# Several transformer layers: attention, gated FFN, convolution, gated mixer, cross-attention, expert lookup

A Trainium2 kernel in raw Bass, and a series of changes to it. Each change is traced through the code, then its result is given.

The kernel runs a stack of layers on 256 tokens of width 1024, with the residual kept in `h`. Weight chunks listed in `STREAM` are loaded by `fetch` into three `raw` slots, and `split` divides each chunk into a rounded part `wH` and a remainder `wL`, so that three matmuls stand for one fp32 product. Matmuls accumulate in eight PSUM banks, and the Scalar and Vector engines read the banks out and do the norms, softmaxes and selections. A call through a `Lane` that signals returns a semaphore and a count; later calls wait on such tokens, `free[b]` holds the tokens that a bank's next writer waits on, and `done[n]` that of a chunk's last matmul. Generators such as `att_fill` and `route` place independent work between the steps of a latency-bound loop.

## The inputs

The reference program's inputs, by name, type and shape:

~~~text
x: float32 [1, 256, 1024]
attn_w_qkv: float32 [1, 1024, 3072]
attn_w_o: float32 [1, 1024, 1024]
attn_lambda_q1: float32 [1, 64]
attn_lambda_k1: float32 [1, 64]
attn_lambda_q2: float32 [1, 64]
attn_lambda_k2: float32 [1, 64]
attn_subln_g: float32 [1, 128]
conv_w_in: float32 [1, 1024, 3072]
conv_w: float32 [1, 3, 1024]
conv_w_out: float32 [1, 1024, 1024]
ffn_w_gate: float32 [2, 1024, 2816]
ffn_w_up: float32 [2, 1024, 2816]
ffn_w_down: float32 [2, 2816, 1024]
ln1_g: float32 [2, 1024]
ln1_b: float32 [2, 1024]
ln2_g: float32 [2, 1024]
ln2_b: float32 [2, 1024]
mem_2: float32 [1, 256, 1024]
mix_norm_g_2: float32 [1, 1024]
w_in_2: float32 [1, 1024, 3592]
conv_w_2: float32 [1, 4, 1024]
conv_b_2: float32 [1, 1024]
igate_b_2: float32 [1, 4]
fgate_b_2: float32 [1, 4]
mlstm_norm_g_2: float32 [1, 512]
sb_norm_g_2: float32 [1, 512]
w_out_2: float32 [1, 1024, 1024]
xattn_norm_g_2: float32 [1, 1024]
mem_norm_g_2: float32 [1, 1024]
xattn_wq_2: float32 [1, 1024, 1024]
xattn_wkv_2: float32 [1, 1024, 2048]
xattn_wo_2: float32 [1, 1024, 1024]
ffn_norm_g_2: float32 [1, 1024]
peer_wq_2: float32 [1, 1024, 2048]
peer_subkeys_2: float32 [1, 8, 2, 128, 128]
peer_u_2: float32 [1, 16384, 1024]
peer_v_2: float32 [1, 16384, 1024]
final_norm_g_2: float32 [1024]
~~~

## The kernel

This version passes the check below. Parts that the changes do not touch are left out, as marked.

~~~python
import numpy as np
import concourse.bass as bass
from concourse import mybir
from concourse.alu_op_type import AluOpType as ALU
F32 = mybir.dt.float32
BF16 = mybir.dt.bfloat16
F32R = mybir.dt.float32r
U32 = mybir.dt.uint32
ACT = mybir.ActivationFunctionType
AX = mybir.AxisListType.X
P = 128
D = 1024
KT = D // P
S = 256
FT = 22
CW = 2048
NR = 3
NS = 3
NG = 3
UW = 1024
UR = 4
US = 3
GB = 4
NA = 3
ALPHA = 4.0 ** 0.25
LAM0 = 0.2
BASE = 16512
GAINS = ["mem", "ln1g0", "ln1b0", "ln2g0", "ln2b0", "ln1g1", "ln1b1", "ln2g1", "ln2b1",
         "mix", "heads", "xattn", "ffn"]
FEED = (2, 2, 2, 2, 2, 2, 1, 1, 1, 1, 1, 1, 1, 1, 1, 1, 1, 1, 1, 1)
TAILS = (2, 2, 2)
MEMORY = [("xk", i) for i in range(4)] + [("xv", i) for i in range(4)]
M = (3, 4, 5, 6)
STREAM = ([("qkv", 2 * b + i) for b in (0, 2, 4, 1, 3, 5) for i in range(2)] + MEMORY[:M[0]]
          + [("wo", i) for i in range(4)] + MEMORY[M[0]:M[1]]
          + [("gu0", i) for i in range(FT)] + [("dn0", i) for i in range(FT // 2)] + MEMORY[M[1]:M[2]]
          + [("cin", i) for i in range(12)] + [("cout", i) for i in range(4)] + MEMORY[M[2]:M[3]]
          + [("gu1", i) for i in range(FT)] + [("dn1", i) for i in range(FT // 2)] + MEMORY[M[3]:]
          + [("win", i) for i in range(14)] + [("wout", i) for i in (2, 3, 0, 1)]
          + [("xq", i) for i in range(4)] + [("xo", i) for i in range(4)]
          + [("pq", i) for i in range(8)] + [("sk", 0)])
POOLED = ("xk", "xv", "wo", "xq", "xo")
SHARED = ("win", "wout")
HALVES = ("xk", "xv")
STEADY = ("gu0", "cin", "gu1", "pq")
CC = {"cos": (0, 256), "sin": (256, 256), "amask": (512, 512), "cmask": (1024, 512),
      "keep": (1536, 256), "sneg": (1792, 256), "tri": (2048, 128), "ones": (2176, 128)}
CWID = 2304
def flat(items):
    out = []
    for x in items:
        if x is None:
            continue
        if len(x) == 2 and isinstance(x[1], int):
            out.append(x)
        else:
            out += flat(x)
    return out
class Lane:
    def __init__(self, eng, sem, turn=False):
        self.eng, self.sem, self.count, self.seen, self.turn = eng, sem, 0, {}, turn
    def wait(self, *after):
        for sem, value in flat(after):
            if self.seen.get(sem.name, 0) < value:
                self.seen[sem.name] = value
                self.eng.wait_ge(sem, value)
    def __call__(self, fn, *after, sig=True):
        self.wait(after, [(self.sem, self.count - 1)] if self.turn else None)
        r = fn(self.eng)
        if not sig:
            return None
        r.then_inc(self.sem, 1)
        self.count += 1
        return (self.sem, self.count)
    def dma(self, fn, sem, total, *after):
        self.wait(after)
        fn(self.eng).then_inc(sem, 16)
        return (sem, total)
def build(nc, a, out, ctx):
    def sem(name):
        return ctx.enter_context(nc.semaphore(name))
    at = [BASE]
    def sb(name, shape, dt=F32, off=None):
        size = int(np.prod(shape[1:])) * (2 if dt == BF16 else 4)
        size = -(-size // 32) * 32
        if off is None:
            off = at[0]
            at[0] += size
        else:
            o = off[0]
            off[0] += size
            assert off[0] <= nc.sbuf_usable_end, (name, off[0], nc.sbuf_usable_end)
            off = o
        return nc.alloc_sbuf_tensor_at(name, list(shape), dt, offset=off)
    PE, AC, DV, GP, SP = (Lane(e, sem(n), t) for e, n, t in (
        (nc.tensor, "s_pe", False), (nc.scalar, "s_act", True), (nc.vector, "s_dve", True),
        (nc.gpsimd, "s_pool", False), (nc.sync, "s_sp", False)))
    banks = ctx.enter_context(nc.psum_tensor("banks", [P, 8, 512], F32))
    ps = [banks[:, i, :] for i in range(8)]
    free = [[] for _ in range(8)]
    raw = [sb(f"raw{i}", [P, CW]) for i in range(2)]
    xH = sb("xH", [P, KT, S], F32R)
    xL = sb("xL", [P, KT, S], F32R)
# ... lines 104 to 109 left out
    OX = at[0]
# ... lines 111 to 116 left out
    OV = at[0]
    s_raw = [sem(f"s_raw{i}") for i in range(NR)]
    s_gn = [sem(f"s_gn{i}") for i in range(NG)]
    s_x, s_id, s_cst, s_lam, s_sub, s_mem, s_cw, s_c4, s_gw, s_gb = (
        sem(n) for n in ("s_x0", "s_id", "s_cst", "s_lam", "s_sub", "s_mem", "s_cw", "s_c4", "s_gw", "s_gb"))
    s_out, s_hs, s_gl, s_x1, s_iota = sem("s_out"), sem("s_hs"), sem("s_gl"), sem("s_x1"), sem("s_iota")
    hs = nc.dram_tensor("h_scratch", [P, 2, D], F32).ap()
    gel = nc.dram_tensor("gelu_scratch", [P, P, S], F32).ap()
    id_t = SP.dma(lambda e: e.dma_start(ident[:, :], a["ident"]), s_id, 16)
    split_a, split_v, done, raw_t = {}, {}, {}, {}
    def fetch(n):
        if n >= len(STREAM):
            return
        name, i = STREAM[n]
        r = n % NR
        raw_t[n] = SP.dma(lambda e: e.dma_start(raw[r][:, :], a[name][i]), s_raw[r], 16 * (n // NR + 1),
                          split_a.get(n - NR), split_v.get(n - NR))
    nsplit = [0]
    def split(upto):
        while nsplit[0] < min(upto, len(STREAM)):
            n = nsplit[0]
            r, s = n % NR, n % NS
            name, i = STREAM[n]
            lane = GP if name in POOLED or (name == "qkv" and n >= 6) or (name in SHARED and n % 2) or (name in STEADY and i < NS) else DV
            split_a[n], split_v[n] = [], []
            parts = [slice(0, CW // 2), slice(CW // 2, CW)] if n == 0 or name in HALVES or (name in STEADY and i < 1) else [slice(0, CW)]
            for c in parts:
                split_a[n].append(AC(lambda e: e.activation(wH[s][:, c], raw[r][:, c], ACT.Copy), raw_t[n], done[n - NS] if n >= NS else None))
                split_v[n].append(lane(lambda e: e.tensor_tensor(wL[s][:, c], raw[r][:, c], wH[s][:, c].bitcast(F32), ALU.subtract),
                                       split_a[n], done[n - NS] if n >= NS else None))
            fetch(n + NR)
            nsplit[0] += 1
    nuse = [0]
    def take(name, i, ahead=NS):
        n = nuse[0]
        assert STREAM[n] == (name, i), (STREAM[n], name, i)
        nuse[0] += 1
        split(n + ahead)
        return n, wH[n % NS], wL[n % NS], [[split_a[n][i], split_v[n][i]] for i in (0, -1)]
    def ahead():
        split(nuse[0] + NS)
    gain_t, gain_use = {}, {}
    def load_gain(n):
        if n >= len(GAINS):
            return
        g = n % NG
        gain_t[n] = GP.dma(lambda e: e.dma_start(gn[g][:, :], a["gains"][n:n + 1, :].broadcast_to([P, D])),
                           s_gn[g], 16 * (n // NG + 1), gain_use.get(n - NG))
    def gain(name):
        n = GAINS.index(name)
        return gn[n % NG], gain_t[n]
    def gain_used(name, tok):
        n = GAINS.index(name)
        gain_use[n] = tok
        load_gain(n + NG)
    x_t = [SP.dma(lambda e, j=j: e.dma_start(h[:, j, :], a["x"][:, j, :]), (s_x, s_x1)[j], 16) for j in range(2)]
    for n in range(NR):
        fetch(n)
    GP.wait(raw_t[NR - 1])
    for n in range(NG):
        load_gain(n)
    def mm(o, l, r, start, stop, *after, sig=False):
        return PE(lambda e: e.matmul(o, l, r, start=start, stop=stop), *after, sig=sig)
    def transpose(o, i, *after, sig=False):
        k = i.shape[0]
        return PE(lambda e: e.transpose(o, i, ident[:k, :k]), *after, sig=sig)
    def whole(g):
        while True:
            try:
                next(g)
            except StopIteration as end:
                return end.value
    def cols(bank, off, H, L, wh, wl, wcol, after, xt):
        for k in range(KT):
            w0 = k * 256 + wcol
            o = ps[bank][:, off:off + S]
            mm(o, wh[:, w0:w0 + P], H[:, k, :], k == 0, False, xt[k // 4], after[k // 4], free[bank] if k == 0 else None)
            mm(o, wh[:, w0:w0 + P], L[:, k, :], False, False)
            t = mm(o, wl[:, w0:w0 + P], H[:, k, :], False, k == KT - 1, sig=k == KT - 1)
        return t
    def pair_cols(name, c, bank, H, L, xt):
        idx, wh, wl, wt = take(name, c)
        cols(bank, 0, H, L, wh, wl, 0, wt, xt)
        yield
        t = cols(bank, S, H, L, wh, wl, P, wt, xt)
        done[idx] = t
        return t
    def rows(name, order, H, L, after, tail=1):
        order = list(order)
        n = len(order) - tail
        def piece(c, w_, t, kk, begin, end, sig):
            idx, wh, wl, wt = w_
            k = 2 * c + kk
            ts = slice(t * P, t * P + P)
            for part_, (l, w) in enumerate(((H, wh), (H, wl), (L, wh))):
                for e in range(2):
                    b = 2 * t + e
                    w0 = kk * D + e * 512
                    first, last = begin and part_ == 0, end and part_ == 2
                    tok = mm(ps[b][:, :], l[:, k, ts], w[:, w0:w0 + 512], first, last, after[c], wt[kk], free[b] if first else None,
                             sig=last or (sig and part_ == 2 and e == 1))
                    if last:
                        free[b] = [tok]
            return tok
        for i, c in enumerate(order[:n]):
            w_ = take(name, c)
            for kk in range(2):
                for t in range(2):
                    tok = piece(c, w_, t, kk, i == 0 and kk == 0, False, kk == 1 and t == 1)
                if kk == 0:
                    yield
            done[w_[0]] = tok
            yield
        ws = [take(name, c, NS - i) for i, c in enumerate(order[n:])]
        for t in range(2):
            for i, (c, w_) in enumerate(zip(order[n:], ws)):
                for kk in range(2):
                    end = i == tail - 1 and kk == 1
                    tok = piece(c, w_, t, kk, n == 0 and i == 0 and kk == 0, end, t == 1 and kk == 1)
                if t == 1:
                    done[w_[0]] = tok
            if t == 0:
                yield
        return [free[b][0] for b in range(4)]
# ... lines 241 to 260 left out
    def part(dH, dL, src, *after):
        t1 = AC(lambda e: e.activation(dH, src, ACT.Copy), after)
        t2 = DV(lambda e: e.tensor_tensor(dL, src, dH.bitcast(F32), ALU.subtract), t1, after)
        return [t1, t2]
# ... lines 265 to 276 left out
    def turn(nat, toks, H, L):
        return [list(x) for x in zip(*(turn_half(nat, j, toks[j], H, L) for j in range(2)))]
# ... lines 279 to 285 left out
    def warm(fn):
        AC(lambda e: e.activation(lamv[:, 7:8], ident[:, 0:1], fn), id_t, (AC.sem, AC.count))
    def root(dst, src, mul, e, after):
        t = AC(lambda eng: eng.activation(src, src, ACT.Sqrt, scale=mul, bias=eps[:, e:e + 1]), after, eps_t)
        return lambda: DV(lambda eng: eng.reciprocal(dst, src), t)
    junk_t = [None]
    def square(src, bias, total, *after):
        if bias is None:
            junk_t[0] = AC(lambda e: e.activation(junk[:, :], src, ACT.Square, accum_out=total), after, junk_t[0])
        else:
            junk_t[0] = AC(lambda e: e.activation(junk[:, :], src, ACT.Square, bias=bias, accum_out=total), after, junk_t[0])
        return junk_t[0]
    def add_norm(banks_t, g, b, tmp, early=True, then=None):
        (gw, gt), (bw, bt) = gain(g), gain(b)
        half = [slice(0, 512), slice(512, D)]
        def add(j):
            t = []
            for e2 in range(2):
                hv = h[:, j, half[e2]]
                t.append(DV(lambda e: e.scalar_tensor_tensor(hv, hv, ALPHA, ps[2 * j + e2][:, :], ALU.mult, ALU.add,
                                                             accum_out=mv[:, j, e2:e2 + 1]), banks_t[2 * j + e2]))
                free[2 * j + e2] = [t[-1]]
            m = DV(lambda e: e.tensor_scalar(mv[:, j, 2:3], mv[:, j, 0:1], mv[:, j, 1:2], -1.0 / D, ALU.add, ALU.mult), t)
            return [t, m, square(h[:, j, :], mv[:, j, 2:3], rs[:, j, 0:1], m, t)]
        def scale(dst, j, after):
            return DV(lambda e: e.scalar_tensor_tensor(dst, h[:, j, :], mv[:, j, 2:3], gw[:, :], ALU.add, ALU.mult), after, gt)
        def shift(src, j, t, after):
            return [DV(lambda e, q=q: e.scalar_tensor_tensor(h[:, j, half[q]], src[:, half[q]], rs[:, j, 1:2], bw[:, half[q]], ALU.mult, ALU.add),
                       after, t, bt) for q in range(2)]
        s0 = add(0)
        a0 = scale(tmp[0], 0, s0[:2])
        r0 = root(rs[:, 0, 1:2], rs[:, 0, 0:1], 1.0 / D, 0, s0[2])
        if not early:
            s1 = add(1)
        res = [shift(tmp[0], 0, r0(), [a0, s0])]
        if then is not None:
            f0 = then(0, res[0])
        split(nuse[0] + 2)
        if early:
            s1 = add(1)
        r1 = root(rs[:, 1, 1:2], rs[:, 1, 0:1], 1.0 / D, 0, s1[2])
        a1 = scale(tmp[1], 1, s1[:2])
        n_t = [f0()] if then is not None else []
        res.append(shift(tmp[1], 1, r1(), [a1, s1]))
        if then is not None:
            n_t.append(then(1, res[1])())
        gain_used(g, res[1])
        gain_used(b, res[1])
        return (res, n_t) if then is not None else res
    def rms(src, j, toks, nat, g, after=None):
        gw, gt = gain(g)
        r = root(rs[:, j, 3:4], rs[:, j, 2:3], 1.0 / D, 1, square(src[:, j, :], None, rs[:, j, 2:3], toks))
        def rest():
            t = r()
            res = []
            for q in range(2):
                cs = slice(512 * q, 512 * q + 512)
                res.append(DV(lambda e: e.scalar_tensor_tensor(nat[:, j, cs], src[:, j, cs], rs[:, j, 3:4], gw[:, cs], ALU.mult, ALU.mult),
                              t, gt, toks, after))
            if j:
                gain_used(g, res)
            return res
        return rest
    def add_rms(banks_t, nat, g, after=None):
        sums, res = [], []
        for j in range(2):
            sums.append([])
            for e2 in range(2):
                k = 2 * j + e2
                hv = h[:, j, e2 * 512:e2 * 512 + 512]
                sums[j].append(DV(lambda e: e.tensor_tensor(hv, hv, ps[k][:, :], ALU.add), banks_t[k]))
                free[k] = [sums[j][-1]]
            res.append(rms(h, j, sums[j], nat, g, after))
        return sums, [f() for f in res]
# ... lines 360 to 363 left out
    OW = o[0]
    def const(name):
        c0, n = CC[name]
        return cst[:, c0:c0 + n]
    QK = sb("QK", [P, 2, 2048], off=o)
# ... lines 369 to 371 left out
    QT = sb("QT", [P, 8, S], off=o)
    nat2 = sb("nat2", [P, 2, D], off=[o[0]])
    KTt = sb("KT", [P, 8, S], off=o)
    V = sb("V", [P, 2, D], off=o)
# ... lines 376 to 379 left out
    AT = [sb(f"AT{i}", [P, 2, P], off=o) for i in range(2)]
# ... lines 381 to 432 left out
    def mem_chunk(bank):
# ... lines 434 to 458 left out
        return keep
    qkv_keep(0, 0, whole(blocks("qkv", 0, xH, xL, 0, xt)))
    t = DV(lambda e: e.tensor_tensor(lpr[:, :, :], lq[:, 0:2, :], lq[:, 2:4, :], ALU.mult), lam_t)
    t = DV(lambda e: e.reduce_sum(lamv[:, 0:2], lpr[:, :, :], AX), t)
# ... lines 463 to 466 left out
    mn_t = [f() for f in [rms(nat, j, mem_t, nat2, "mem") for j in range(2)]]
    qkv_keep(2, 2, whole(blocks("qkv", 4, xH, xL, 2, xt)))
    rope_q = rope(0, 0)
    mt += turn(nat2, mn_t, mH, mL)
    v0 = blocks("qkv", 8, xH, xL, 0, xt)
    next(v0)
    rope_k = rope(1, 0)
    qk_turn(0, 0, rope_q, 4)
    next(v0)
    qk_turn(1, 0, rope_k, 6)
    units = [(hd, j) for hd in range(8) for j in range(2)]
    at_p, use_p, AT_t, O_t, on_t, o_t = {}, {}, {}, {}, {}, {}
    def att_scores(u):
        hd, j = units[u]
        i, nk, q = u % 2, P * (j + 1), hd // 4
        dep = [T_t[0, j, q]] + [T_t[1, jj, q] for jj in range(j + 1)]
        for c in range(2):
            cs = slice(64 * c, 64 * c + 64)
            t = mm(ps[4 + c][:, 0:nk], QT[cs, hd, j * P:j * P + P], KTt[cs, hd, 0:nk], True, True,
                   dep, free[4 + c], sig=c == 1)
        sv = Sm[i][:, :, 0:nk]
        mk = const("amask")[:, j * S:j * S + nk].unsqueeze(1).broadcast_to([P, 2, nk])
        t = DV(lambda e: e.tensor_tensor(sv, banks[:, 4:6, 0:nk], mk, ALU.add), t, use_p.get(u - 2))
        free[4] = free[5] = [t]
        m = sm[i]
        t = DV(lambda e: e.tensor_reduce(m[:, 0:2], sv, AX, ALU.max, negate=True), t)
        ex = [AC(lambda e, c=c: e.activation(Sm[i][:, c, 0:nk], Sm[i][:, c, 0:nk], ACT.Exp, bias=m[:, c:c + 1],
                                             accum_out=m[:, 2 + c:3 + c]), t) for c in range(2)]
        t = DV(lambda e: e.reciprocal(m[:, 4:6], m[:, 2:4]), ex)
        t2 = DV(lambda e: e.tensor_scalar(m[:, 6:7], m[:, 5:6], lamv[:, 5:6], None, ALU.mult), t, nlam_t)
        t = DV(lambda e: e.tensor_scalar(Sm[i][:, 0, 0:nk], Sm[i][:, 0, 0:nk], m[:, 4:5], None, ALU.mult), t)
        at_p[u] = DV(lambda e: e.scalar_tensor_tensor(Am[i][:, 0:nk], Sm[i][:, 1, 0:nk], m[:, 6:7], Sm[i][:, 0, 0:nk],
                                                      ALU.mult, ALU.add), t, t2, use_p.get(u - 2))
    def att_turn(u):
        hd, j = units[u]
        b, i = 6 + u % 2, u % 2
        for k in range(j + 1):
            t = transpose(ps[b][:, k * P:k * P + P], Am[i][:, k * P:k * P + P], at_p[u], free[b], sig=k == j)
        use_p[u] = t
        AT_t[u] = AC(lambda e: e.activation(AT[i][:, 0:j + 1, :].rearrange("p a b -> p (a b)"), ps[b][:, 0:P * (j + 1)], ACT.Copy), t, O_t.get(u - 2))
    def att_out(u):
        hd, j = units[u]
        b, i, g, n = 6 + u % 2, u % 2, u // 4 % 2, u % 4
        ov = ps[b][:, S:S + P]
        for k in range(j + 1):
            t = mm(ov, AT[i][:, k, :], V[:, k, hd * P:hd * P + P], k == 0, k == j, AT_t[u], qk_t[4 + hd // 4, k], sig=k == j)
        t1 = AC(lambda e: e.activation(Og[g][:, n, :], ov, ACT.Copy), t, o_t.get(u // 4 - 2))
        t2 = AC(lambda e: e.activation(junk[:, 0:P], ov, ACT.Square, accum_out=ss[g][:, 0, n:n + 1]), t, junk_t[0], on_t.get(u // 4 - 2))
        junk_t[0] = t2
        O_t[u] = [t1, t2]
        free[b] = [t1, t2]
    def att_norm(g):
        s = ss[g % 2]
        t = root(s[:, 1, :], s[:, 0, :], 1.0 / P, 0, [O_t[u] for u in range(4 * g, 4 * g + 4)])()
        on_t[g] = [DV(lambda e, n=n: e.scalar_tensor_tensor(Og[g % 2][:, n, :], Og[g % 2][:, n, :], s[:, 1, n:n + 1], sub[:, :], ALU.mult, ALU.mult),
                      t, sub_t) for n in range(4)]
    def att_join(g, b):
        for n in range(4):
            t = transpose(ps[b][:, n * P:n * P + P], Og[g % 2][:, n, :], on_t[g], free[b], sig=n == 3)
        src = ps[b][:, :].rearrange("p (k t) -> p k t", k=2)
        o_t[g] = part(oH[:, 2 * g:2 * g + 2, :], oL[:, 2 * g:2 * g + 2, :], src, t, [T_t[x] for x in T_t])
        assert len(T_t) == 8
        free[b] = [o_t[g][1]]
    wo_t = []
    def att_fill():
# ... lines 532 to 539 left out
        qk_turn(0, 1, rq, 2)
        qkv_keep(3, 0, (yield from k1))
        rk = rope(1, 1)
        yield
        v1 = blocks("qkv", 10, xH, xL, 2, xt)
        yield next(v1)
        yield next(v1)
        qk_turn(1, 1, rk, 0)
        qkv_keep(5, 2, (yield from v1))
        yield
        for i in range(M[0]):
            (yield from mem_chunk(i % 2))()
            yield
        wo_t.extend((yield from rows("wo", range(4), oH, oL, o_t)))
    fill = att_fill()
    for u in range(20):
        if 2 <= u < 18:
            att_turn(u - 2)
        if u < 16:
            att_scores(u)
        if u >= 6 and u % 4 == 2:
            att_norm(u // 4 - 1)
        if u >= 7 and u % 4 == 3:
            att_join(u // 4 - 1, 6 + (u + 1) % 2)
        for _ in range(FEED[u]):
            next(fill)
        if 2 <= u < 18:
            att_out(u - 2)
    warm(ACT.Sqrt)
    for _ in fill:
        pass
    ln_t = add_norm(wo_t, "ln1g0", "ln1b0", [nat[:, 0, :], nat[:, 1, :]], False)
    o = [OW]
    fH = sb("fH", [P, FT, S], F32R, off=o)
    fL = sb("fL", [P, FT, S], F32R, off=o)
    tmp = [sb(f"tmp{i}", [P, D], off=[o[0] + 4096 * i]) for i in range(2)]
    tmp = [x[:, :] for x in tmp]
    sg = [sb(f"sg{i}", [P, S], off=o) for i in range(2)]
    fv = [sb(f"fv{i}", [P, S], off=o) for i in range(2)]
    o = [o[0] + 4096]
    def swiglu(layer, toks):
        f_t = []
        for f in range(FT):
            b, i = 4 + f % 4, f % 2
            if f == 0:
                tu, xt = turn_cols(f"gu{layer}", b, h, toks, xH, xL, M[1 + 2 * layer] - M[2 * layer])
            else:
                tu = whole(pair_cols(f"gu{layer}", f, b, xH, xL, xt))
            old = f_t[f - 2] if f >= 2 else None
            t1 = AC(lambda e: e.activation(sg[i][:, :], ps[b][:, 0:S], ACT.Silu), tu, old)
            t2 = DV(lambda e: e.tensor_tensor(fv[i][:, :], sg[i][:, :], ps[b][:, S:2 * S], ALU.mult), t1, old)
            free[b] = [t2]
            t3 = AC(lambda e: e.activation(fH[:, f, :], fv[i][:, :], ACT.Copy), t2)
            f_t.append([t3, DV(lambda e: e.tensor_tensor(fL[:, f, :], fv[i][:, :], fH[:, f, :].bitcast(F32), ALU.subtract), t3)])
        warm(ACT.Sqrt)
        return whole(rows(f"dn{layer}", range(FT // 2), fH, fL, [f_t[2 * c:2 * c + 2] for c in range(FT // 2)], TAILS[2 * layer]))
    ln_t = add_norm(swiglu(0, ln_t), "ln2g0", "ln2b0", tmp)
    o = [OW + 8192]
    yc = sb("yc", [P, KT, S], off=o)
    up = [sb(f"up{i}", [P, S + 2], off=o) for i in range(2)]
    cw = sb("cw", [P, KT, 3], off=o)
    cw_t = GP.dma(lambda e: e.dma_start(cw[:, :, :], a["convw"]), s_cw, 16, wo_t)
    pad_t = [DV(lambda e, i=i: e.memset(up[i][:, 0:2], 0.0)) for i in range(2)]
    y_t = []
    for c in range(8):
        b, i = 4 + c % 4, c % 2
        if c == 0:
            tu, xt = turn_cols("cin", b, h, ln_t, xH, xL, M[2] - M[1])
        else:
            tu = whole(pair_cols("cin", c, b, xH, xL, xt))
# ... lines 610 to 614 left out
        for q in (1, 2):
            t = DV(lambda e, q=q: e.scalar_tensor_tensor(yc[:, c, :], up[i][:, q:S + q], cw[:, c, q:q + 1], yc[:, c, :], ALU.mult, ALU.add), t)
        y_t.append(t)
    z_t = []
# ... lines 619 to 622 left out
            b, i = 4 + n % 4, n % 2
            tb = cols(b, 0, xH, xL, wh, wl, q * P, wt, xt)
            t2 = DV(lambda e: e.tensor_tensor(fv[i][:, :], yc[:, n, :], ps[b][:, 0:S], ALU.mult), tb, y_t[n], z_t[n - 2] if n >= 2 else None)
            free[b] = [t2]
            t3 = AC(lambda e: e.activation(fH[:, n, :], fv[i][:, :], ACT.Copy), t2)
            z_t.append([t3, DV(lambda e: e.tensor_tensor(fL[:, n, :], fv[i][:, :], fH[:, n, :].bitcast(F32), ALU.subtract), t3)])
        done[idx] = tb
    warm(ACT.Sqrt)
    ln_t = add_norm(whole(rows("cout", range(4), fH, fL, [z_t[2 * c:2 * c + 2] for c in range(4)], TAILS[1])), "ln1g1", "ln1b1", tmp)
    dn_t = swiglu(1, ln_t)
    o = [OW]
    ct = sb("ct", [P, 8, 5], off=o)
    gwt = sb("gwt", [P, KT, 8], off=o)
    gbt = sb("gbt", [4, 2], off=o)
    selt = sb("selt", [4, 4, P], off=o)
    qp = [sb(f"qp{i}", [P, 2, S + 3], off=o) for i in range(2)]
    xm = sb("xm", [P, 2, D], off=[o[0]])
    qm = sb("qm", [P, 8, S], off=[o[0]])
    qs = sb("qs", [P, 4, S], off=o)
# ... lines 642 to 650 left out
    PT = [sb(f"PT{i}", [P, 2, P], off=o) for i in range(2)]
# ... lines 652 to 657 left out
    mO = [sb(f"mO{i}", [P, 4, P], off=o) for i in range(2)]
    s8 = [sb(f"s8{i}", [P, 2, 8], off=o) for i in range(4)]
    eH = sb("eH", [P, KT, S], F32R, off=o)
    eL = sb("eL", [P, KT, S], F32R, off=o)
    c4_t = GP.dma(lambda e: e.dma_start(ct[:, :, :], a["conv4"]), s_c4, 16, dn_t)
    GP.dma(lambda e: e.dma_start(gwt[:, :, :], a["gatew"]), s_gw, 16, dn_t)
    GP.dma(lambda e: e.dma_start(gbt[:, :], a["gateb"]), s_gw, 32, dn_t)
    gw_t = GP.dma(lambda e: e.dma_start(selt[:, :, :], a["sel"]), s_gw, 48, dn_t)
    ln_t, n_t = add_norm(dn_t, "ln2g1", "ln2b1", tmp, then=lambda j, t: rms(h, j, t, xm, "mix", dn_t))
    pad_t = [DV(lambda e, i=i: e.memset(qp[i][:, :, 0:3], 0.0), dn_t) for i in range(2)]
    def gates_turn():
        for j in range(2):
            transpose(ps[7][:, 8 * j:8 * j + 4], gmm[:, j * P:j * P + P], t_mm, free[7])
            t = transpose(ps[7][:, 8 * j + 4:8 * j + 8], gng[:, j * P:j * P + P], t_ng, sig=True)
        gcv = ps[7][:, 0:16].rearrange("p (j a b) -> p j a b", j=2, a=2)
        t1 = DV(lambda e: e.tensor_scalar(gc[:, :, 0, :], gcv[:, :, 0, :], -1.0, None, ALU.mult), t)
        t2 = DV(lambda e: e.tensor_copy(gc[:, :, 1, :], gcv[:, :, 1, :]), t)
        free[7] = [t2]
        return [t1, t2]
    hg, hg_t = gain("heads")
    sq_t = {}
    def st_heads(w, c, t=None):
        b = 4 + 2 * w + c
        t = t or whole(pair_cols("win", 2 * w + c, b, xH, xL, xt))
        dst = (qs if w == 0 else ks)[:, 2 * c:2 * c + 2, :].rearrange("p a t -> p (a t)")
        sq_t[w, c] = AC(lambda e: e.activation(dst, ps[b][:, :], ACT.Copy, scale=0.125 if w == 0 else 1.0), t, n_t, xt)
        free[b] = [sq_t[w, c]]
    t, xt = turn_cols("win", 4, xm, n_t, xH, xL, 8 - M[3])
    st_heads(0, 0, t)
    for g in range(2):
        for k in range(KT):
            for part_, (H, sig_) in enumerate(((xH, False), (xL, k == KT - 1))):
                t = mm(ps[0][0:4, g * S:g * S + S], gwt[:, k, 4 * g:4 * g + 4], H[:, k, :].bitcast(F32),
                       k == 0 and part_ == 0, k == KT - 1 and part_ == 1, xt, gw_t, free[0], sig=sig_ and g == 1)
    t_i = DV(lambda e: e.tensor_scalar(gi_i[:, :], ps[0][0:4, 0:S], gbt[:, 0:1], None, ALU.add), t, gw_t)
# ... lines 693 to 783 left out
    def ml_silu(c):
        silu_t[c] = AC(lambda e: e.activation(qm[:, 2 * c:2 * c + 2, :], qm[:, 2 * c:2 * c + 2, :], ACT.Silu), qp_t[c])
# ... lines 786 to 824 left out
    def ml_join(g, b):
        for n in range(4):
            t = transpose(ps[b][:, n * P:n * P + P], mO[g][:, n, :], mn_t["on", g], free[b], sig=n == 3)
        e_t[g] = part(eH[:, 2 * g:2 * g + 2, :], eL[:, 2 * g:2 * g + 2, :], ps[b][:, :].rearrange("p (k t) -> p k t", k=2), t)
        free[b] = [e_t[g][1]]
# ... lines 830 to 850 left out
    def ml_fill():
        og_t.extend(keep_block(og, 2, (yield from blocks("win", 12, xH, xL, 2, xt)), ACT.Sigmoid))
        yield
        wout_t.extend((yield from rows("wout", (2, 3, 0, 1), eH, eL, e_t)))
# ... lines 855 to 880 left out
    o = [OW]
    xn = sb("xn", [P, 2, D], off=o)
    xq = sb("xq", [P, KT, S], off=o)
    aH = sb("aH", [P, KT, S], F32R, off=o)
    aL = sb("aL", [P, KT, S], F32R, off=o)
    pr = [sb(f"pr{i}", [P, 2, S], off=o) for i in range(2)]
    pT = [sb(f"pT{i}", [P, 2, S], off=o) for i in range(2)]
    px = [sb(f"px{i}", [P, 3, 2], off=o) for i in range(2)]
    r_t, n_t = add_rms(wout_t, xn, "xattn", wout_t)
    qx_t, xp_t, pp_t, pT_t, ox_t, a_t, xo_t = {}, {}, {}, {}, {}, {}, []
    def x_query(c):
        t = first_q if c == 0 else (yield from pair_cols("xq", c, c, xH, xL, xt))
        qx_t[c] = AC(lambda e: e.activation(xq[:, 2 * c:2 * c + 2, :].rearrange("p a t -> p (a t)"), ps[c][:, :], ACT.Copy, scale=1.0 / 16), t, wout_t)
        free[c] = [qx_t[c]]
    def x_scores(hd):
        b, i = 4 + hd % 2, hd % 2
        for j in range(2):
            for k in range(2):
                t = mm(ps[b][:, j * S:j * S + S], xq[:, 2 * hd + k, j * P:j * P + P], xk[:, 2 * hd + k, :], k == 0, k == 1,
                       qx_t[hd], kx_t[hd], free[b], sig=j == 1 and k == 1)
        m = px[i]
        sv = ps[b][:, :].rearrange("p (j s) -> p j s", j=2)
        t = DV(lambda e: e.tensor_reduce(m[:, 0, :], sv, AX, ALU.max, negate=True), t, xp_t.get(hd - 2))
        ex = [AC(lambda e, j=j: e.activation(pr[i][:, j, :], sv[:, j, :], ACT.Exp, bias=m[:, 0, j:j + 1], accum_out=m[:, 1, j:j + 1]),
                 t, pp_t.get(hd - 2)) for j in range(2)]
        free[b] = ex
        t = DV(lambda e: e.reciprocal(m[:, 2, :], m[:, 1, :]), ex)
        xp_t[hd] = [DV(lambda e, j=j: e.tensor_scalar(pr[i][:, j, :], pr[i][:, j, :], m[:, 2, j:j + 1], None, ALU.mult), t) for j in range(2)]
    def x_turn(hd):
        i = hd % 2
        for k in range(2):
            for j in range(2):
                t = transpose(ps[6][:, (2 * k + j) * P:(2 * k + j) * P + P], pr[i][:, j, k * P:k * P + P], xp_t[hd], free[6], sig=k == 1 and j == 1)
        pp_t[hd] = t
        pT_t[hd] = AC(lambda e: e.activation(pT[i][:, :, :].rearrange("p k t -> p (k t)"), ps[6][:, :], ACT.Copy), t, ox_t.get(hd - 2))
# ... lines 916 to 924 left out
    def x_fill():
        for c in (2, 3):
            yield from x_query(c)
            yield
        xo_t.extend((yield from rows("xo", range(4), aH, aL, a_t)))
# ... lines 930 to 942 left out
            x_out(hd - 1)
    warm(ACT.Sqrt)
    for _ in fill:
        pass
    o = [OW - 16384]
    pn = sb("pn", [P, 2, D], off=o)
    qH = sb("qH", [P, 16, S], F32R, off=o)
    qL = sb("qL", [P, 16, S], F32R, off=o)
    r_t, n_t = add_rms(xo_t, pn, "ffn", xo_t)
    q_t = []
    for c in range(8):
        b = 4 + c % 4
        if c == 0:
            t, xt = turn_cols("pq", b, pn, n_t, xH, xL)
        else:
            t = whole(pair_cols("pq", c, b, xH, xL, xt))
        r = part(qH[:, 2 * c:2 * c + 2, :].rearrange("p a t -> p (a t)"), qL[:, 2 * c:2 * c + 2, :].rearrange("p a t -> p (a t)"),
                 ps[b][:, :], t)
        free[b] = [r[1]]
# ... lines 962 to 965 left out
    OG = o[0]
# ... lines 967 to 976 left out
    GO = o[0]
    G = sb("G", [P, 2, P, P], off=o)
# ... lines 979 to 1023 left out
    def sub_scores(j, q):
# ... lines 1025 to 1035 left out
        done[last_chunk] = t
    h_t = SP.dma(lambda e: e.dma_start(hs, h[:, :, :]), s_hs, 16, r_t)
    iob_t = GP(lambda e: e.iota(iob[:, :, :].rearrange("p i t -> p (i t)"), [[1, P], [0, GB]], base=0, channel_multiplier=0,
                                allow_small_or_imprecise_dtypes=True), done[last_chunk - 1], done[last_chunk - 2], n_t)
    sel_t, ev_t = [], []
    NEG = -3.0e38
    def top16(row, w_, vals, inds, dep):
        n = len(row)
        t = [DV(lambda e: e.max(vals[k][:, 0:8], row[k]), dep[k]) for k in range(n)]
        yield
        for k in range(n):
            DV(lambda e: e.max_index(inds[k][:, 0:8], vals[k][:, 0:8], row[k]), t[k])
        yield
        t = [DV(lambda e: e.match_replace(w_[k], vals[k][:, 0:8], row[k], NEG), t[k]) for k in range(n)]
        yield
        t = [DV(lambda e: e.max(vals[k][:, 8:16], w_[k]), t[k]) for k in range(n)]
        yield
        top_t[:] = [DV(lambda e: e.max_index(inds[k][:, 8:16], vals[k][:, 8:16], w_[k]), t[k]) for k in range(n)]
        yield
    top_t = []
    def route():
        prev = None
        for j in range(2):
            tops = []
            for q in range(4):
                r = range(4 * q, 4 * q + 4)
                yield from top16([sc[:, j, x, :] for x in r], [wk[x % 4][:, 0:P] for x in r], [tv[:, x, :] for x in r],
                                 [ti[:, x, :] for x in r], [[sc_t[j, q], prev, ev_t]] * 4)
                tops += top_t
            tf_t = DV(lambda e: e.tensor_copy(tf[:, :, :], ti[:, :, :]), tops)
            s1 = tv[:, :, :].rearrange("p (h c) k -> p h c k", c=2)
            cv = cand[:, :, :].rearrange("p h (a b) -> p h a b", a=16)
            c_t = []
            for hd in range(8):
                c_t.append(DV(lambda e: e.tensor_tensor(cv[:, hd, :, :], s1[:, hd, 0, :].unsqueeze(2).broadcast_to([P, 16, 16]),
                                                        s1[:, hd, 1, :].unsqueeze(1).broadcast_to([P, 16, 16]), ALU.add), tops, sc_t[1, 3]))
                if hd % 2:
                    yield
            tops = []
            for q in range(2):
                r = range(4 * q, 4 * q + 4)
                yield from top16([cand[:, x, :] for x in r], [wk[x % 4][:, :] for x in r], [bv[:, x, :] for x in r],
                                 [bp[:, x, :] for x in r], [[c_t[x], prev] for x in r])
                tops += top_t
            t = DV(lambda e: e.tensor_tensor(ei[0][:, :, :], bv[:, :, :], bv[:, :, 0:1].broadcast_to([P, 8, 16]), ALU.subtract), tops)
            t = AC(lambda e: e.activation(ei[0][:, :, :], ei[0][:, :, :], ACT.Exp), t)
            t = DV(lambda e: e.reduce_sum(gs[:, :, 0], ei[0][:, :, :], AX), t)
            t = DV(lambda e: e.reciprocal(gs[:, :, 1], gs[:, :, 0]), t)
            g_t = DV(lambda e: e.tensor_tensor(bv[:, :, :], ei[0][:, :, :], gs[:, :, 1:2].broadcast_to([P, 8, 16]), ALU.mult), t)
            yield
            u0 = DV(lambda e: e.tensor_scalar(bq[0][:, :, :], bp[:, :, :], 4, None, ALU.logical_shift_right), tops)
            u1 = DV(lambda e: e.tensor_scalar(bq[1][:, :, :], bp[:, :, :], 15, None, ALU.bitwise_and), tops)
            f_t = [DV(lambda e: e.tensor_copy(bf[i][:, :, :], bq[i][:, :, :]), u0, u1) for i in range(2)]
            yield
            e_t = []
            tfv = tf[:, :, :].rearrange("p (h c) k -> p h c k", c=2)
            for i in range(2):
                t = DV(lambda e: e.tensor_tensor(eq[:, :, :], bf[i][:, :, :].rearrange("p a b -> p (a b)").unsqueeze(2).broadcast_to([P, P, 16]),
                                                 iota[:, 0:16].unsqueeze(1).broadcast_to([P, P, 16]), ALU.is_equal), f_t[i], e_t[-1:], iota_t)
                yield
                ev = eq[:, :, :].rearrange("p (h k) a -> p h k a", h=8)
                t = DV(lambda e: e.tensor_tensor(ev, ev, tfv[:, :, i, :].unsqueeze(2).broadcast_to([P, 8, 16, 16]), ALU.mult), t, tf_t)
                yield
                e_t.append(DV(lambda e: e.reduce_sum(ei[i][:, :, :].rearrange("p a b -> p (a b)"), eq[:, :, :], AX), t, g_t))
                yield
            prev = (yield (e_t[0], e_t[1], g_t))
    def picks_turn(j, toks):
        b = j
        for i, src in enumerate((ei[0], ei[1], bv)):
            t = transpose(ps[b][:, i * P:i * P + P], src[:, :, :].rearrange("p a b -> p (a b)"), toks[i], free[b], sig=i == 2)
        ev_t.append(t)
        return t
    def picks_keep(j, t):
        b = j
        tj = slice(j * P, j * P + P)
        c1 = DV(lambda e: e.tensor_copy(i1T[:, tj], ps[b][:, 0:P]), t, n_t)
        c2 = DV(lambda e: e.tensor_copy(i2T[:, tj], ps[b][:, P:2 * P]), t)
# ... lines 1113 to 1120 left out
    NB = S // GB
# ... lines 1122 to 1125 left out
        def wide(x):
            return x[:, tt].unsqueeze(1).broadcast_to([P, P, GB])
# ... lines 1128 to 1164 left out
    def ex_load(i):
        if i < P:
            rb_t[i] = SP.dma(lambda e: e.dma_start(st[i % 4][:, :], gel[i]), s_rb[i % 4], 16 * (i // 4 + 1),
                             st_t[i], st_t[P - 4 + i % 4], m_t.get(i - 4))
# ... lines 1169 to 1199 left out
    for i in range(P):
# ... lines 1201 to 1213 left out
        if turned_t is not None:
            picks_keep(len(sel_t), turned_t)
            turned_t = None
        if found is not None and waited:
            turned_t = pend = picks_turn(len(sel_t), found)
            found = None
        waited = found is not None
        for _ in range(1 if sel_t or i % 2 else 2):
            if work is not None and found is None:
# ... lines 1223 to 1246 left out
    for j in range(2):
# ... lines 1248 to 1255 left out
        SP.dma(lambda e: e.dma_start(out[j], pn[:, j, :]), s_out, 16 * (j + 1), t)
    SP.wait((s_out, 32))
    assert nuse[0] == len(STREAM)
def constants():
# ... lines 1260 to 1264 left out
    for j in range(2):
        for name, fn in (("cos", np.cos), ("sin", np.sin)):
            c0 = CC[name][0] + j * P
            c[:, c0:c0 + P] = np.tile(fn(ang[j * P:j * P + P]).astype(np.float32), (1, 16))
# ... lines 1269 to 1284 left out
    return {"consts": c, "ident": np.eye(P, dtype=np.float32),
            "iota": np.tile(np.arange(P, dtype=np.float32)[None, :], (P, 1)), "sel": sel}
def layout(v):
    def side(w, n):
        e = w.shape[1] // n
        return w.reshape(KT, P, e, n).transpose(2, 1, 0, 3).reshape(e, P, KT * n)
    def deep(w, kk):
        c = w.shape[0] // (P * kk)
        return w.reshape(c, kk, P, w.shape[1]).transpose(0, 2, 1, 3).reshape(c, P, kk * w.shape[1])
    def block(w):
        b = w.shape[1] // 512
        return w.reshape(2, 4, P, b, 512).transpose(3, 0, 2, 1, 4).reshape(2 * b, P, CW)
    def pair(x, y):
        return np.stack([x.reshape(D, -1, P), y.reshape(D, -1, P)], 2).reshape(D, -1)
    def rows2(x):
        return x.reshape(2, P, D).transpose(1, 0, 2)
    out = constants()
    out["x"] = rows2(v["x"][0])
    out["mem"] = rows2(v["mem_2"][0])
    out["qkv"] = block(v["attn_w_qkv"][0])
    out["wo"] = deep(v["attn_w_o"][0], 2)
    for i in range(2):
        out[f"gu{i}"] = side(pair(v["ffn_w_gate"][i], v["ffn_w_up"][i]), 256)
        out[f"dn{i}"] = deep(v["ffn_w_down"][i], 2)
    ci = v["conv_w_in"][0]
    out["cin"] = np.concatenate([side(pair(ci[:, D:2 * D], ci[:, 2 * D:]), 256), side(ci[:, :D], 256)])
    out["cout"] = deep(v["conv_w_out"][0], 2)
    wi = v["w_in_2"][0]
    out["win"] = np.concatenate([side(wi[:, 2056:2568], 256), side(wi[:, 2568:3080], 256), block(wi[:, 3080:3592]),
                                 block(wi[:, 1024:1536]), side(pair(wi[:, :512], wi[:, 512:1024]), 256), block(wi[:, 1536:2048])])
    out["gatew"] = wi[:, 2048:2056].reshape(KT, P, 8).transpose(1, 0, 2)
    out["gateb"] = np.stack([v["igate_b_2"][0], v["fgate_b_2"][0]], 1)
    out["wout"] = deep(v["w_out_2"][0], 2)
    out["xk"] = side(v["xattn_wkv_2"][0][:, :D], 256)
    out["xv"] = side(v["xattn_wkv_2"][0][:, D:], 256)
    out["xq"] = side(v["xattn_wq_2"][0], 256)
    out["xo"] = deep(v["xattn_wo_2"][0], 2)
    out["pq"] = side(v["peer_wq_2"][0], 256)
    out["sk"] = v["peer_subkeys_2"][0].reshape(16, P, P).transpose(2, 0, 1).reshape(1, P, CW)
    u = v["peer_u_2"][0].reshape(P, P, KT, P).transpose(0, 3, 2, 1).reshape(P, P, D)
    out["eu"] = u
    out["ev"] = v["peer_v_2"][0].reshape(P, P, D)
    out["convw"] = v["conv_w"][0].reshape(3, KT, P).transpose(2, 1, 0)
    c4 = np.concatenate([v["conv_w_2"][0], v["conv_b_2"]], 0)
# ... lines 1329 to 1338 left out
def kernel(**inputs):
    from contextlib import ExitStack
    import concourse.bacc as bacc
    from concourse.bass_utils import run_bass_kernel_spmd
    nc = bacc.Bacc("TRN2", target_bir_lowering=False, num_devices=1)
    arrays = layout({k: np.asarray(x) for k, x in inputs.items()})
    aps = {k: nc.dram_tensor("in_" + k, list(x.shape), F32, kind="ExternalInput").ap() for k, x in arrays.items()}
    out = nc.dram_tensor("out_0", [2, P, D], F32, kind="ExternalOutput").ap()
# ... lines 1347 to 1351 left out
~~~

## The check

Each version is built for the chip and then run in the instruction-level simulator with its race detector on. The run must end, and the outputs must be finite and agree with the reference within bounds. A version can fail by a data race (a PSUM bank conflict among them), a semaphore race, a deadlock, NaN or inf, wrong values, a read of memory that it has not written, or a refusal by the build. The simulator fills memory that was never written with NaN and refuses most reads of bytes that still belong to an earlier tile.

## Change 1, to the kernel above

This one passes the check and is taken as given; a later change starts from it.

~~~diff
--- before.py
+++ after.py
@@ -24,6 +24,7 @@
 NA = 3
 ALPHA = 4.0 ** 0.25
 LAM0 = 0.2
+PAUSE = (2, 2)
 BASE = 16512
 GAINS = ["mem", "ln1g0", "ln1b0", "ln2g0", "ln2b0", "ln1g1", "ln1b1", "ln2g1", "ln2b1",
          "mix", "heads", "xattn", "ffn"]
@@ -76,7 +77,7 @@
         self.wait(after)
         fn(self.eng).then_inc(sem, 16)
         return (sem, total)
-def build(nc, a, out, ctx):
+def build(nc, a, out, ctx, taps=None):
     def sem(name):
         return ctx.enter_context(nc.semaphore(name))
     at = [BASE]
@@ -175,6 +176,15 @@
     GP.wait(raw_t[NR - 1])
     for n in range(NG):
         load_gain(n)
+    ntap = [0]
+    def tap(name, ap, *after):
+        if taps is not None and name in taps:
+            ntap[0] += 1
+            GP.dma(lambda e: e.dma_start(taps[name], ap), s_tap, 16 * ntap[0], *after)
+            for lane in (GP, AC, DV, PE, SP):
+                lane.wait((s_tap, 16 * ntap[0]))
+    if taps is not None:
+        s_tap = sem("s_tap")
     def mm(o, l, r, start, stop, *after, sig=False):
         return PE(lambda e: e.matmul(o, l, r, start=start, stop=stop), *after, sig=sig)
     def transpose(o, i, *after, sig=False):
@@ -478,7 +488,7 @@
     at_p, use_p, AT_t, O_t, on_t, o_t = {}, {}, {}, {}, {}, {}
     def att_scores(u):
         hd, j = units[u]
-        i, nk, q = u % 2, P * (j + 1), hd // 4
+        b, i, nk, q = 4 + u % 2, u % 2, P * (j + 1), hd // 4
         dep = [T_t[0, j, q]] + [T_t[1, jj, q] for jj in range(j + 1)]
         for c in range(2):
             cs = slice(64 * c, 64 * c + 64)
@@ -569,6 +579,7 @@
     for _ in fill:
         pass
     ln_t = add_norm(wo_t, "ln1g0", "ln1b0", [nat[:, 0, :], nat[:, 1, :]], False)
+    tap("ln1_0", h[:, :, :], ln_t)
     o = [OW]
     fH = sb("fH", [P, FT, S], F32R, off=o)
     fL = sb("fL", [P, FT, S], F32R, off=o)
@@ -594,6 +605,7 @@
         warm(ACT.Sqrt)
         return whole(rows(f"dn{layer}", range(FT // 2), fH, fL, [f_t[2 * c:2 * c + 2] for c in range(FT // 2)], TAILS[2 * layer]))
     ln_t = add_norm(swiglu(0, ln_t), "ln2g0", "ln2b0", tmp)
+    tap("ln2_0", h[:, :, :], ln_t)
     o = [OW + 8192]
     yc = sb("yc", [P, KT, S], off=o)
     up = [sb(f"up{i}", [P, S + 2], off=o) for i in range(2)]
@@ -629,6 +641,7 @@
         done[idx] = tb
     warm(ACT.Sqrt)
     ln_t = add_norm(whole(rows("cout", range(4), fH, fL, [z_t[2 * c:2 * c + 2] for c in range(4)], TAILS[1])), "ln1g1", "ln1b1", tmp)
+    tap("ln1_1", h[:, :, :], ln_t)
     dn_t = swiglu(1, ln_t)
     o = [OW]
     ct = sb("ct", [P, 8, 5], off=o)
@@ -664,6 +677,7 @@
     GP.dma(lambda e: e.dma_start(gbt[:, :], a["gateb"]), s_gw, 32, dn_t)
     gw_t = GP.dma(lambda e: e.dma_start(selt[:, :, :], a["sel"]), s_gw, 48, dn_t)
     ln_t, n_t = add_norm(dn_t, "ln2g1", "ln2b1", tmp, then=lambda j, t: rms(h, j, t, xm, "mix", dn_t))
+    tap("ln2_1", h[:, :, :], ln_t)
     pad_t = [DV(lambda e, i=i: e.memset(qp[i][:, :, 0:3], 0.0), dn_t) for i in range(2)]
     def gates_turn():
         for j in range(2):
@@ -887,6 +901,7 @@
     pT = [sb(f"pT{i}", [P, 2, S], off=o) for i in range(2)]
     px = [sb(f"px{i}", [P, 3, 2], off=o) for i in range(2)]
     r_t, n_t = add_rms(wout_t, xn, "xattn", wout_t)
+    tap("x1", h[:, :, :], r_t)
     qx_t, xp_t, pp_t, pT_t, ox_t, a_t, xo_t = {}, {}, {}, {}, {}, {}, []
     def x_query(c):
         t = first_q if c == 0 else (yield from pair_cols("xq", c, c, xH, xL, xt))
@@ -949,6 +964,7 @@
     qH = sb("qH", [P, 16, S], F32R, off=o)
     qL = sb("qL", [P, 16, S], F32R, off=o)
     r_t, n_t = add_rms(xo_t, pn, "ffn", xo_t)
+    tap("x2", h[:, :, :], r_t)
     q_t = []
     for c in range(8):
         b = 4 + c % 4
@@ -1053,6 +1069,9 @@
         top_t[:] = [DV(lambda e: e.max_index(inds[k][:, 8:16], vals[k][:, 8:16], w_[k]), t[k]) for k in range(n)]
         yield
     top_t = []
+    def pause(j):
+        for _ in range(PAUSE[j]):
+            yield
     def route():
         prev = None
         for j in range(2):
@@ -1092,12 +1111,12 @@
             for i in range(2):
                 t = DV(lambda e: e.tensor_tensor(eq[:, :, :], bf[i][:, :, :].rearrange("p a b -> p (a b)").unsqueeze(2).broadcast_to([P, P, 16]),
                                                  iota[:, 0:16].unsqueeze(1).broadcast_to([P, P, 16]), ALU.is_equal), f_t[i], e_t[-1:], iota_t)
-                yield
+                yield from pause(j)
                 ev = eq[:, :, :].rearrange("p (h k) a -> p h k a", h=8)
                 t = DV(lambda e: e.tensor_tensor(ev, ev, tfv[:, :, i, :].unsqueeze(2).broadcast_to([P, 8, 16, 16]), ALU.mult), t, tf_t)
-                yield
+                yield from pause(j)
                 e_t.append(DV(lambda e: e.reduce_sum(ei[i][:, :, :].rearrange("p a b -> p (a b)"), eq[:, :, :], AX), t, g_t))
-                yield
+                yield from pause(j)
             prev = (yield (e_t[0], e_t[1], g_t))
     def picks_turn(j, toks):
         b = j
~~~

## Change 2, to the kernel above

~~~diff
--- before.py
+++ after.py
@@ -24,6 +24,7 @@
 NA = 3
 ALPHA = 4.0 ** 0.25
 LAM0 = 0.2
+PAUSE = (2, 2)
 BASE = 16512
 GAINS = ["mem", "ln1g0", "ln1b0", "ln2g0", "ln2b0", "ln1g1", "ln1b1", "ln2g1", "ln2b1",
          "mix", "heads", "xattn", "ffn"]
@@ -1316,7 +1317,7 @@
     out["gateb"] = np.stack([v["igate_b_2"][0], v["fgate_b_2"][0]], 1)
     out["wout"] = deep(v["w_out_2"][0], 2)
     out["xk"] = side(v["xattn_wkv_2"][0][:, :D], 256)
-    out["xv"] = side(v["xattn_wkv_2"][0][:, D:], 256)
+    out["xv"] = deep(v["xattn_wkv_2"][0][:, D:], 2)
     out["xq"] = side(v["xattn_wq_2"][0], 256)
     out["xo"] = deep(v["xattn_wo_2"][0], 2)
     out["pq"] = side(v["peer_wq_2"][0], 256)
~~~

The change packs the `xv` weights on the host with `deep(..., 2)` instead of `side(..., 256)`, and adds a constant `PAUSE` that nothing shown reads. Two things are to be checked: whether the array from `deep` has the chunk count and shape that `fetch` copies into `raw`, and whether `mem_chunk` indexes the `xv` columns of `wH` and `wL` in the order in which the host packs them.

The `xv` matrix is 1024 by 1024. `side(w, 256)` gives 4 chunks of [128, 2048], and `deep(w, 2)` computes c = 1024 / 256 = 4 and also gives 4 chunks of [128, 2048]. `fetch` copies `a[name][i]` into `raw[r][:, :]` with the same bytes per row, so the build accepts the array and every load, split and token is unchanged.

The order inside a chunk differs. With `side`, chunk i holds 256 columns of all eight row tiles, at column k * 256 + n. With `deep`, it holds all 1024 columns of row tiles 2i and 2i + 1, at kk * 1024 + n. In chunk 0, column 256 of partition p was w[128 + p, 0]; it is now w[p, 256].

No device line changes, so the program that is correct for the first order multiplies memory features by weights of other rows and columns. `mem_chunk(bank)` also takes one bank for a chunk, while a `deep` chunk adds to 1024 columns of both token tiles. The cross-attention values are finite but wrong, and they pass through `xo` into `h` and the output.

Verdict: it gives wrong values.

Result: the version gave wrong values.

~~~text
output 0 (1, 256, 1024): relative error 1.243e+00 (under 2e-2 is asked for); farthest at (0, 81, 639): -39.529972076416016 for 14.093500137329102
~~~

## Change 3, to the kernel above

~~~diff
--- before.py
+++ after.py
@@ -41,7 +41,6 @@
           + [("pq", i) for i in range(8)] + [("sk", 0)])
 POOLED = ("xk", "xv", "wo", "xq", "xo")
 SHARED = ("win", "wout")
-HALVES = ("xk", "xv")
 STEADY = ("gu0", "cin", "gu1", "pq")
 CC = {"cos": (0, 256), "sin": (256, 256), "amask": (512, 512), "cmask": (1024, 512),
       "keep": (1536, 256), "sneg": (1792, 256), "tri": (2048, 128), "ones": (2176, 128)}
@@ -137,9 +136,9 @@
             n = nsplit[0]
             r, s = n % NR, n % NS
             name, i = STREAM[n]
-            lane = GP if name in POOLED or (name == "qkv" and n >= 6) or (name in SHARED and n % 2) or (name in STEADY and i < NS) else DV
+            lane = GP if name in POOLED or (name in SHARED and n % 2) or (name in STEADY and i < NS) else DV
             split_a[n], split_v[n] = [], []
-            parts = [slice(0, CW // 2), slice(CW // 2, CW)] if n == 0 or name in HALVES or (name in STEADY and i < 1) else [slice(0, CW)]
+            parts = [slice(0, CW // 2), slice(CW // 2, CW)] if n == 0 else [slice(0, CW)]
             for c in parts:
                 split_a[n].append(AC(lambda e: e.activation(wH[s][:, c], raw[r][:, c], ACT.Copy), raw_t[n], done[n - NS] if n >= NS else None))
                 split_v[n].append(lane(lambda e: e.tensor_tensor(wL[s][:, c], raw[r][:, c], wH[s][:, c].bitcast(F32), ALU.subtract),
~~~

The change deletes `HALVES`, splits every chunk but the first in one piece, and moves the subtract of later `qkv` chunks from GP to DV. Two things are to be checked: whether readers of `wH` and `wL` wait for the whole chunk when `split_a[n]` and `split_v[n]` hold one token, and whether the `qkv` subtracts in DV's queue wait only on work that can finish without later DV instructions.

`take` returns `[[split_a[n][i], split_v[n][i]] for i in (0, -1)]`. With one piece, entries 0 and -1 are the same pair of tokens, and each covers columns 0 to 2047. `cols` waits on `after[k // 4]` and `rows` on `wt[kk]`, so every matmul in them waits for the whole chunk, both `wH` and `wL`. `fetch` passes the complete lists `split_a.get(n - NR)` and `split_v.get(n - NR)`, so a `raw` slot is refilled only after both passes have read it.

Chunks 6 to 11 of `qkv` now subtract on DV. Each subtract waits on its AC copy and on `done[n - NS]`, the last matmul of the chunk three earlier in that slot. The copy waits on its load and the same `done`. A `Lane` call returns its own semaphore and count, so readers wait on the vector semaphore for these chunks. All these tokens come from calls already issued, so no subtract waits on a later DV instruction. `done[n - NS]` also follows the old remainder's subtract, which orders the overwrite of `wL[s]`. The chunks are complete and the queues drain.

Verdict: it passes the check.

Result: the version passed the check.

## Change 4, on top of change 1

~~~diff
--- before.py
+++ after.py
@@ -492,12 +492,12 @@
         dep = [T_t[0, j, q]] + [T_t[1, jj, q] for jj in range(j + 1)]
         for c in range(2):
             cs = slice(64 * c, 64 * c + 64)
-            t = mm(ps[4 + c][:, 0:nk], QT[cs, hd, j * P:j * P + P], KTt[cs, hd, 0:nk], True, True,
-                   dep, free[4 + c], sig=c == 1)
+            t = mm(ps[b][:, c * S:c * S + nk], QT[cs, hd, j * P:j * P + P], KTt[cs, hd, 0:nk], True, True,
+                   dep, free[b] if c == 0 else None, sig=c == 1)
         sv = Sm[i][:, :, 0:nk]
         mk = const("amask")[:, j * S:j * S + nk].unsqueeze(1).broadcast_to([P, 2, nk])
-        t = DV(lambda e: e.tensor_tensor(sv, banks[:, 4:6, 0:nk], mk, ALU.add), t, use_p.get(u - 2))
-        free[4] = free[5] = [t]
+        t = DV(lambda e: e.tensor_tensor(sv, ps[b][:, :].rearrange("p (c s) -> p c s", c=2)[:, :, 0:nk], mk, ALU.add), t, use_p.get(u - 2))
+        free[b] = [t]
         m = sm[i]
         t = DV(lambda e: e.tensor_reduce(m[:, 0:2], sv, AX, ALU.max, negate=True), t)
         ex = [AC(lambda e, c=c: e.activation(Sm[i][:, c, 0:nk], Sm[i][:, c, 0:nk], ACT.Exp, bias=m[:, c:c + 1],
@@ -570,7 +570,7 @@
         if u >= 6 and u % 4 == 2:
             att_norm(u // 4 - 1)
         if u >= 7 and u % 4 == 3:
-            att_join(u // 4 - 1, 6 + (u + 1) % 2)
+            att_join(u // 4 - 1, 4 + (u + 1) % 2)
         for _ in range(FEED[u]):
             next(fill)
         if 2 <= u < 18:
~~~

The change puts both score blocks of an attention unit into one bank, alternating between banks 4 and 5, and moves `att_join` from bank 6 to bank 4. Two things are to be checked: whether the two `start=True` matmuls, reading partitions 0-63 and 64-127, can both write `ps[b]` with each result intact, and whether `free[4]` and `free[5]` order every reuse by `att_scores` and `att_join`.

In unit 0, `b` is 4 and `nk` is 128. The matmul for c = 0 reads `QT` and `KTt` on partitions 0 to 63 and writes columns 0 to 127 of `ps[4]`; the one for c = 1 reads partitions 64 to 127 and writes columns 256 to 383 of the same bank. Both write output partitions 0 to 127. The two are different row tiles of the array, which the Trainium skill's TensorE page says run concurrently. The first has `sig=False`, and the second waits only on `dep`, so nothing holds it back until the first has finished. Disjoint columns do not help: the PSUM page says that two row tiles writing one bank and quadrant at once raise a collision at 4 or more fp32 columns. In the version it starts from, they wrote `ps[4]` and `ps[5]`.

Reuse of the banks is ordered. `att_scores` waits on `free[b]` and leaves its DV read there. `att_join` always gets bank 4, waits on `free[4]` and leaves the subtract that follows its AC copy. The pair inside one unit is the data race, and a chip would be harmed by it too.

Verdict: it fails with a data race.

Result: the version failed with a data race.

~~~text
PsumBankConflict: PSUM bank conflict (core 0): PE WRITE(banks) and the earlier PE WRITE(banks) both use PSUM bank 4, partitions 0-31, and nothing orders them: the earlier instruction is PE instruction #169 and engine PE is only synchronized with PE instructions through #164. PSUM collision: two Tensor Engine matmuls from different row tiles (stationary operands at SBUF partitions 0 and 64, tiling mode 64x128) write the same PSUM bank quadrant (partitions 0-127 and 0-127) without ordering. The PE array runs different row tiles of one tiling mode concurrently; on trn2 this is NRT error 1004 (PSUM_COLLISION) at 4 or more fp32 columns per matmul and silently wrong sums at 1-2 columns. Order the two with a semaphore wait, or put them on different banks. (neuron-cc's scheduler fences such pairs, in a pass concourse does not run; Tile serializes the accesses to each PSUM bank.)
[cut]
~~~
